# A change to a kernel

A Trainium2 kernel in Tile. Each change is traced through the code before it is run; then its result is given, and at the end why.

## The inputs

From the reference program:

~~~python
D_MODEL = 2048
BATCH = 1
SEQ = 256
DEPTH = 2
MIX_WIDTH = D_MODEL
A_HEAD_DIM = 64
A_WIDTH = 3 * D_MODEL // 8
A_Q_HEADS = A_WIDTH // A_HEAD_DIM
A_KV_HEADS = A_Q_HEADS // 3
A_GROUP = A_Q_HEADS // A_KV_HEADS
A_KV_WIDTH = A_KV_HEADS * A_HEAD_DIM
WINDOW = 128
ATTN_BLOCK = 128
ROPE_THETA = 500000.0
ROT_DIM = A_HEAD_DIM // 4
B_WIDTH = D_MODEL // 4
B_CONV_WIDTH = 31
C_HEAD_DIM = 128
C_HEADS = (MIX_WIDTH - A_WIDTH - B_WIDTH) // C_HEAD_DIM
C_WIDTH = C_HEADS * C_HEAD_DIM
C_CONV_WIDTH = 4
CHUNK = 64
EPS = 1e-6
MAX_POS_OFFSET = 4096
COL_SPLITS = (A_WIDTH, A_KV_WIDTH, A_KV_WIDTH, A_WIDTH,
              2 * B_WIDTH, B_WIDTH,
              3 * C_WIDTH, C_HEADS, C_HEADS, C_WIDTH)
IN_COLS = sum(COL_SPLITS)
kernel_name = "hybrid_swa_conformer_gdn_parallel"
_drawn_inputs = setup_inputs
def setup_inputs(seed: int = 0) -> dict:
    key = jax.random.key(seed)
    ks = jax.random.split(key, 24)
    nrm = jax.random.normal
    x = nrm(ks[0], (BATCH, SEQ, D_MODEL), jnp.float32)
    offset = jax.random.randint(ks[1], (BATCH, 1), 0, MAX_POS_OFFSET, dtype=jnp.int32)
    positions = (offset + jnp.arange(SEQ, dtype=jnp.int32)[None, :]).astype(jnp.int32)
    norm_w = 1.0 + 0.02 * nrm(ks[2], (DEPTH, D_MODEL))
    w_in = nrm(ks[3], (DEPTH, D_MODEL, IN_COLS)) * D_MODEL ** -0.5
    q_norm_w = 1.0 + 0.02 * nrm(ks[4], (DEPTH, A_HEAD_DIM))
    k_norm_w = 1.0 + 0.02 * nrm(ks[5], (DEPTH, A_HEAD_DIM))
    sinks = nrm(ks[6], (DEPTH, A_Q_HEADS))
    b_conv_w = nrm(ks[7], (DEPTH, B_CONV_WIDTH, B_WIDTH)) * B_CONV_WIDTH ** -0.5
    b_conv_b = 0.02 * nrm(ks[8], (DEPTH, B_WIDTH))
    b_ln_w = 1.0 + 0.02 * nrm(ks[9], (DEPTH, B_WIDTH))
    b_ln_b = 0.02 * nrm(ks[10], (DEPTH, B_WIDTH))
    b_pw_w = nrm(ks[11], (DEPTH, B_WIDTH, B_WIDTH)) * B_WIDTH ** -0.5
    b_pw_b = 0.02 * nrm(ks[12], (DEPTH, B_WIDTH))
    c_conv_w = nrm(ks[13], (DEPTH, C_CONV_WIDTH, 3 * C_WIDTH)) * C_CONV_WIDTH ** -0.5
    c_a_log = jnp.log(jax.random.uniform(ks[14], (DEPTH, C_HEADS), minval=1.0, maxval=16.0))
    dt = jnp.exp(jax.random.uniform(ks[15], (DEPTH, C_HEADS),
                                    minval=math.log(1e-3), maxval=math.log(1e-1)))
    c_dt_bias = dt + jnp.log(-jnp.expm1(-dt))
    c_onorm_w = 1.0 + 0.02 * nrm(ks[16], (DEPTH, C_HEAD_DIM))
    w_out = nrm(ks[17], (DEPTH, MIX_WIDTH, D_MODEL)) * MIX_WIDTH ** -0.5
    return {"x": x, "positions": positions, "norm_w": norm_w, "w_in": w_in,
            "q_norm_w": q_norm_w, "k_norm_w": k_norm_w, "sinks": sinks,
            "b_conv_w": b_conv_w, "b_conv_b": b_conv_b, "b_ln_w": b_ln_w,
            "b_ln_b": b_ln_b, "b_pw_w": b_pw_w, "b_pw_b": b_pw_b,
            "c_conv_w": c_conv_w, "c_a_log": c_a_log, "c_dt_bias": c_dt_bias,
            "c_onorm_w": c_onorm_w, "w_out": w_out}
def setup_inputs(seed=0):
    import zlib
    import numpy as np
    out = dict(_drawn_inputs(seed))
    spreads = {}
    factors = {'norm_w': 3.141,
     'q_norm_w': 8.0,
     'k_norm_w': 8.0,
     'sinks': 15.795,
     'b_conv_b': 5.644,
     'b_ln_w': 8.0,
     'b_ln_b': 8.0,
     'b_pw_b': 7.192,
     'c_onorm_w': 5.515}
    for name, (base, spread) in spreads.items():
        noise = np.random.default_rng([zlib.crc32(name.encode()), seed]).standard_normal(out[name].shape)
        drawn = base * np.exp(spread * noise) if base else spread * noise
        out[name] = __import__('jax').numpy.asarray(drawn.astype(out[name].dtype))
    for name, factor in factors.items():
        out[name] = (out[name] * factor).astype(out[name].dtype)
    return out
~~~

## The kernel

This version passes the check below. Parts that the changes do not touch are left out, as marked.

~~~python
import math
from contextlib import ExitStack
import concourse.bass as bass
import concourse.tile as tile
from concourse import mybir
from concourse._compat import with_exitstack
F32 = mybir.dt.float32
F32R = mybir.dt.float32r
I32 = mybir.dt.int32
AF = mybir.ActivationFunctionType
ALU = mybir.AluOpType
AX = mybir.AxisListType
PSUM = bass.MemoryType.PSUM
DRAM = bass.MemoryType.DRAM
P = 128
T = 256
D = 2048
KT = D // P
DEPTH = 2
EPS = 1e-6
HA, HKV, DA = 12, 4, 64
HC, DC = 6, 128
BT = 4
KB = 31
KC = 4
QA0, KA0, VA0, ZA0 = 0, 768, 1024, 1280
UB0, ZB0 = 2048, 3072
QC0, KC0, VC0 = 3584, 4352, 5120
BA0, ZC0 = 5888, 5900
NEG = -1.0e30
MAGIC = 12582912.0
TWO_PI = 2.0 * math.pi
CW1 = 6.28125
CW2 = 0.0019350051879882812
CW3 = TWO_PI - CW1 - CW2
PI_LOW = 3.1415925
INV_FREQ = [500000.0 ** (-(2.0 * j) / 16.0) for j in range(8)]
class Background:
    def __init__(self):
        self.chain, self.fill = [], []
    def pump(self, budget):
        for tasks in (self.chain, self.fill):
            while budget > 0 and tasks:
                try:
                    budget -= next(tasks[0])
                except StopIteration:
                    tasks.pop(0)
    def drain(self):
        self.pump(1e30)
@with_exitstack
def hybrid_trunk(ctx: ExitStack, tc: tile.TileContext, x, positions, norm_w, w_in, q_norm_w,
                 k_norm_w, sinks, b_conv_w, b_conv_b, b_ln_w, b_ln_b, b_pw_w, b_pw_b, c_conv_w,
                 c_a_log, c_dt_bias, c_onorm_w, w_out, out, dbg=None):
    nc = tc.nc
    V, S, G, PE = nc.vector, nc.scalar, nc.gpsimd, nc.tensor
    const = ctx.enter_context(tc.tile_pool(name="const", bufs=1))
    wp = ctx.enter_context(tc.tile_pool(name="wp", bufs=4))
    xp = ctx.enter_context(tc.tile_pool(name="xp", bufs=1))
    mp = ctx.enter_context(tc.tile_pool(name="mp", bufs=1))
    cp = ctx.enter_context(tc.tile_pool(name="cp", bufs=2))
    dp = ctx.enter_context(tc.tile_pool(name="dp", bufs=1, space=DRAM))
    pacc = ctx.enter_context(tc.tile_pool(name="pacc", bufs=3, space=PSUM))
    pmx = ctx.enter_context(tc.tile_pool(name="pmx", bufs=5, space=PSUM))
    uid = [0]
    def nm(s):
        uid[0] += 1
        return f"{s}_{uid[0]}"
    def big(shape, s, dt=F32):
        return mp.tile(shape, dt, tag="big", bufs=NBIG, name=nm(s))
    def mid(shape, s, dt=F32):
        return mp.tile(shape, dt, tag="mid", bufs=NMID, name=nm(s))
    def sml(shape, s, dt=F32):
        return mp.tile(shape, dt, tag="sml", bufs=NSML, name=nm(s))
    def cmp_(shape, s, dt=F32):
        return cp.tile(shape, dt, tag=s, bufs=2, name=nm(s))
    def bank(shape, s):
        return pmx.tile(shape, F32, tag="mx", name=nm(s))
    NBIG, NMID, NSML = 11, 8, 6
    def show(name, ap):
        if dbg is not None and name in dbg:
            nc.sync.dma_start(dbg[name], ap)
    ident = const.tile([P, P], F32, name="ident")
    G.memset(ident, 0.0)
    G.affine_select(out=ident, in_=ident, pattern=[[-1, P]], compare_op=ALU.not_equal, fill=1.0,
                    base=0, channel_multiplier=1)
    ones = const.tile([P, P], F32, name="ones")
    G.memset(ones, 1.0)
    onesr = const.tile([P, P], F32R, name="onesr")
    V.tensor_copy(onesr, ones)
    ucum = const.tile([P, P], F32, name="ucum")
    G.affine_select(out=ucum, in_=ones, pattern=[[1, P]], compare_op=ALU.is_ge, fill=0.0, base=0,
                    channel_multiplier=-1)
    lstr = const.tile([P, P], F32R, name="lstr")
    tmpc = const.tile([P, P], F32, name="tmpc")
    G.affine_select(out=tmpc, in_=ones, pattern=[[-1, P]], compare_op=ALU.is_gt, fill=0.0, base=0,
                    channel_multiplier=1)
    V.tensor_copy(lstr, tmpc)
    mask16 = const.tile([P, 4, 2, 16], F32, name="mask16")
    G.memset(mask16, 0.0)
    G.memset(mask16[:, :, 1, :], 1.0)
    G.affine_select(out=mask16, in_=mask16, pattern=[[-32, 4], [0, 2], [0, 16]],
# ... lines 102 to 104 left out
    amask = const.tile([P, 2, P], F32, name="amask")
# ... lines 106 to 110 left out
    mean_b = const.tile([P, P], F32, name="mean_b")
    G.memset(mean_b, 1.0 / 512.0)
    expo = const.tile([P, 2, 64], F32, name="expo")
    G.memset(expo[:, 0, :], -0.5)
    G.memset(expo[:, 1, :], 0.5)
    def power(dst, src, half, n):
        e = expo[:, half, :n]
        if len(src.shape) == 3:
            e = e.rearrange("p (a b) -> p a b", a=src.shape[1])
        G.tensor_tensor(dst, src, e, ALU.pow)
    prow = const.tile([66, P], F32, name="prow")
    for r0, a, r in ((0, norm_w, 32), (32, b_conv_b, 8), (40, b_ln_w, 8), (48, b_ln_b, 8),
                     (56, b_pw_b, 8), (64, c_onorm_w, 2)):
        S.dma_start(prow[r0:r0 + r, :], a.rearrange("l (k p) -> (l k) p", p=P))
    brow = mid([DEPTH * KB, 512], "brow")
    S.dma_start(brow, b_conv_w.rearrange("l k c -> (l k) c"))
    crow = [big([DEPTH * KC, 9 * P], "crow") for _ in range(2)]
    for i in range(2):
        S.dma_start(crow[i], c_conv_w.rearrange("l k c -> (l k) c")[:, 9 * P * i:9 * P * (i + 1)])
    qkw = const.tile([P, 2, DEPTH, DA], F32, name="qkw")
    S.dma_start(qkw[:, 0], q_norm_w.partition_broadcast(P))
    S.dma_start(qkw[:, 1], k_norm_w.partition_broadcast(P))
    snk = const.tile([P, DEPTH, HA], F32, name="snk")
    S.dma_start(snk, sinks.partition_broadcast(P))
    alog = const.tile([P, DEPTH, HC], F32, name="alog")
    S.dma_start(alog, c_a_log.partition_broadcast(P))
    dtb = const.tile([P, DEPTH, HC], F32, name="dtb")
    S.dma_start(dtb, c_dt_bias.partition_broadcast(P))
    posi = const.tile([P, 2], I32, name="posi")
    S.dma_start(posi, positions.rearrange("o (t p) -> p (o t)", p=P), allow_slow_non_contiguous=True)
    prm = const.tile([P, 66], F32, name="prm")
    cbt = const.tile([P, BT, DEPTH * KB], F32, name="cbt")
    cct = const.tile([P, 18, DEPTH * KC], F32, name="cct")
    def small_params():
        pt = bank([P, 512], "pt")
        PE.transpose(pt[:, :66], prow[:66, :], ident[:66, :66])
        V.tensor_copy(prm, pt[:, :66])
        pt = bank([P, BT, DEPTH * KB], "pt")
        for i in range(BT):
            PE.transpose(pt[:, i, :], brow[:, i * P:(i + 1) * P], ident[:62, :62])
        V.tensor_copy(cbt, pt)
        pt = bank([P, 18, DEPTH * KC], "pt")
        for i in range(18):
            PE.transpose(pt[:, i, :], crow[i // 9][:, (i % 9) * P:(i % 9 + 1) * P], ident[:8, :8])
        V.tensor_copy(cct, pt)
        V.tensor_scalar(prm[:, 40:56], prm[:, 40:56], 0.5, None, ALU.mult)
        V.tensor_scalar(qkw[:, 0], qkw[:, 0], DA ** -0.5, None, ALU.mult)
        S.activation(alog, alog, AF.Exp)
    cs = const.tile([P, 2, 2, 8], F32, name="cs")
    def rope_tables():
# ... lines 161 to 166 left out
        V.tensor_tensor(ang, posf.unsqueeze(2).to_broadcast([P, 2, 8]),
                        invf.unsqueeze(1).to_broadcast([P, 2, 8]), ALU.mult)
        for which, shift in ((0, math.pi / 2), (1, 0.0)):
            n = cmp_([P, 2, 8], "rn")
            r = cmp_([P, 2, 8], "rr")
            V.tensor_scalar(n, ang, 1.0 / TWO_PI, shift / TWO_PI, ALU.mult, ALU.add)
            V.tensor_scalar(n, n, MAGIC, None, ALU.add)
            V.tensor_scalar(n, n, MAGIC, None, ALU.subtract)
            V.scalar_tensor_tensor(r, n, -CW1, ang, ALU.mult, ALU.add)
            V.scalar_tensor_tensor(r, n, -CW2, r, ALU.mult, ALU.add)
            V.scalar_tensor_tensor(r, n, -CW3, r, ALU.mult, ALU.add)
            if shift:
                V.tensor_scalar(r, r, shift, None, ALU.add)
            V.tensor_scalar(r, r, PI_LOW, -PI_LOW, ALU.min, ALU.max)
            S.activation(cs[:, which], r, AF.Sin)
    def stage(parts, n):
        st = wp.tile([P, 8 * 268], F32, tag="st", bufs=3, name=nm("st"))
        v = st[:, :8 * n].rearrange("p (k c) -> p k c", k=8)
        for c0, src in parts:
            nc.sync.dma_start(v[:, :, c0:c0 + src.shape[2]], src)
        return v
    def split(v):
        k, n = v.shape[1], v.shape[2]
        hi = wp.tile([P, 4 * 268], F32R, tag="wh", bufs=4, name=nm("wh"))
        lo = wp.tile([P, 4 * 268], F32R, tag="wl", bufs=4, name=nm("wl"))
        hi = hi[:, :k * n].rearrange("p (k c) -> p k c", k=k)
        lo = lo[:, :k * n].rearrange("p (k c) -> p k c", k=k)
        S.activation(hi, v, AF.Copy)
        V.tensor_tensor(lo, v, hi.bitcast(F32), ALU.subtract)
        return hi, lo
    bg = Background()
    BUD = {"ub": 1.2, "va": 1.3, "c": 0.5, "a": 1.2, "g": 1.2, "out": 1.3}
    ACT_TAPS = 3
    def mm3(acc, wh, wl, ah, al, first, last):
        PE.matmul(acc, wh, ah, start=first, stop=False, skip_group_check=True)
        PE.matmul(acc, wh, al, start=False, stop=False, skip_group_check=True)
        PE.matmul(acc, wl, ah, start=False, stop=last, skip_group_check=True)
    def granules(parts_of):
        for s in range(2):
            v, = [stage(*parts_of(s))]
            for g in range(2):
                yield 8 * s + 4 * g, split(v[:, 4 * g:4 * g + 4, :])
    def channel_block(src, col, act, kind):
        acc = pacc.tile([P, 2, T], F32, tag="acc", name=nm("acc"))
        w = src.rearrange("(k p) c -> p k c", p=P)
        for k0, (hi, lo) in granules(
                lambda s: ([(0, w[:, 8 * s:8 * s + 8, col:col + 256])], 256)):
            for c in range(2):
                cc = slice(c * P, (c + 1) * P)
                for k in range(4):
                    ah, al = act(k0 + k)
                    mm3(acc[:, c, :], hi[:, k, cc], lo[:, k, cc], ah, al,
                        k0 + k == 0 and c == 0, k0 + k == KT - 1)
            bg.pump(BUD[kind])
        return acc
    def token_block(src, cols, act, kind):
        n = sum(b for _, b in cols)
        accs = [pacc.tile([P, 512], F32, tag="acc", name=nm("acc")) for _ in range(2)]
        w = src.rearrange("(k p) c -> p k c", p=P)
        if n <= 268:
            def parts(s):
                r, c0 = [], 0
                for a, b in cols:
                    r.append((c0, w[:, 8 * s:8 * s + 8, a:a + b]))
                    c0 += b
                return r, n
            gr = granules(parts)
            step = 4
        else:
            col = cols[0][0]
            def gen():
                for s in range(4):
                    st = wp.tile([P, 8 * 268], F32, tag="st", bufs=3, name=nm("st"))
                    v = st[:, :2048].rearrange("p (k c) -> p k c", k=4)
                    nc.sync.dma_start(v, w[:, 4 * s:4 * s + 4, col:col + 512])
                    for g in range(2):
                        yield 4 * s + 2 * g, split(v[:, 2 * g:2 * g + 2, :])
            gr = gen()
            step = 2
        for k0, (hi, lo) in gr:
            for k in range(step):
                ah, al = act(k0 + k)
                for tb in range(2):
                    ts = slice(tb * P, (tb + 1) * P)
                    acc = accs[tb][:, :n]
                    f, e = k0 + k == 0, k0 + k == KT - 1
                    PE.matmul(acc, ah[:, ts], hi[:, k, :], start=f, stop=False)
                    PE.matmul(acc, ah[:, ts], lo[:, k, :], start=False, stop=False)
                    PE.matmul(acc, al[:, ts], hi[:, k, :], start=False, stop=e)
            bg.pump(BUD[kind])
        return accs
    xscr = dp.tile([KT // 2, P, 2 * T], F32, name="xscr")
    xh, xl, ssq = {}, {}, {}
    def set_x(l, i, xt):
        nc.sync.dma_start(xscr[i], xt.rearrange("p a t -> p (a t)"))
        for c in range(2):
            k = 2 * i + c
            nw = prm[:, l * KT + k:l * KT + k + 1]
            h = xp.tile([P, T], F32R, tag=f"xh{k}", name=nm("xh"))
            lo = xp.tile([P, T], F32R, tag=f"xl{k}", name=nm("xl"))
            S.activation(h, xt[:, c, :], AF.Copy, scale=nw)
            V.scalar_tensor_tensor(lo, xt[:, c, :], nw, h.bitcast(F32), ALU.mult, ALU.subtract)
            xh[k], xl[k] = h, lo
        sq = mid([P, 2, T], "sq")
        S.activation(sq, xt, AF.Square)
        if i == 0:
            acc = cp.tile([P, 2, T], F32, tag="ssq", bufs=1, name=nm("ssq"))
# ... lines 274 to 277 left out
    def row_of(col, f, name):
        dg = mid([P, 2, P], "dg")
        for tb in range(2):
            V.tensor_scalar(dg[:, tb, :], ident, col[:, tb:tb + 1], f, ALU.mult, ALU.mult)
        ps = bank([P, T], "rowp")
        PE.matmul(ps, ones, dg.rearrange("p a t -> p (a t)"), start=True, stop=True)
        r = cp.tile([P, T], F32, tag=name, bufs=1, name=nm(name)) if name == "hrow" else \
            mid([P, T], name)
        V.tensor_copy(r, ps)
        return r
    def norm_scale(l):
        ps = bank([P, 2], "ssp")
        for tb in range(2):
            for c in range(2):
                PE.matmul(ps[:, tb:tb + 1], ssq[l][:, c, tb * P:(tb + 1) * P], ones[:, 0:1],
                          start=(c == 0), stop=(c == 1))
        m = cmp_([P, 2], "msq")
        V.tensor_scalar(m, ps, 1.0 / D, EPS, ALU.mult, ALU.add)
        rstd = cmp_([P, 2], "rstd")
        power(rstd, m, 0, 2)
        return rstd, row_of(rstd, 0.5, "hrow")
    def bc2(row):
        return row.unsqueeze(1).to_broadcast([P, 2, T])
    def half_silu(dst, hx):
        th = mid([P, 2, T], "th")
        S.activation(th, hx, AF.Tanh)
        V.scalar_tensor_tensor(dst, th, 1.0, hx, ALU.add, ALU.mult)
    def layer(l):
        win, wout = w_in[l], w_out[l]
        act = lambda k: (xh[k], xl[k])
        scale = {}
        def get_scale():
            if not scale:
                scale["rstd"], scale["hrow"] = norm_scale(l)
            return scale["rstd"], scale["hrow"]
        def proj(col, kind):
            acc = channel_block(win, col, act, kind)
            _, hrow = get_scale()
            z = mid([P, 2, T], "z")
            V.tensor_tensor(z, acc, bc2(hrow), ALU.mult)
            return z
        res = {}
        bh = big([P, BT, T], "bh")
        halves = [proj(UB0 + 256 * i, "ub") for i in range(2)]
        for i in range(2):
            g = proj(UB0 + 512 + 256 * i, "ub")
            th = mid([P, 2, T], "th")
            S.activation(th, g, AF.Tanh)
            V.scalar_tensor_tensor(bh[:, 2 * i:2 * i + 2, :], th, 1.0, halves[i], ALU.add,
                                   ALU.mult)
        show(f"bh{l}", bh)
        bg.fill.append(mixer_b(l, bh, res))
        accs = token_block(win, [(VA0, 256), (BA0, 12)], act, "va")
        rstd, hrow = get_scale()
        va = mp.tile([P, 2, HKV, DA], F32, tag="va", bufs=1, name=nm("va"))
        ba = cmp_([P, 2, 2 * HC], "ba")
        for tb in range(2):
            S.activation(va[:, tb].rearrange("p h d -> p (h d)"), accs[tb][:, :256], AF.Copy,
                         scale=rstd[:, tb:tb + 1])
            S.activation(ba[:, tb, :], accs[tb][:, 256:268], AF.Copy, scale=rstd[:, tb:tb + 1])
        beta2, g = c_scalars(l, ba)
        show(f"g{l}", g)
        kT = big([P, HC, T], "ckT")
        ssk = cmp_([P, 2, HC], "ssk")
        ssqq = cmp_([P, 2, HC], "ssqq")
        def conv(ct, z, dst):
            ca = mid([P, 2, T], "ca")
            for c in range(2):
                w = cct[:, ct + c, l * KC:(l + 1) * KC]
                S.activation(ca[:, c, :], z[:, c, :], AF.Copy, scale=w[:, 3:4])
                for s in range(1, 4):
                    V.scalar_tensor_tensor(ca[:, c, s:], z[:, c, :T - s], w[:, 3 - s:4 - s],
                                           ca[:, c, s:], ALU.mult, ALU.add)
            half_silu(dst, ca)
        def sums(src, dst, h0):
            ps = bank([P, 2, 2, DC], "tsum")
            for c in range(2):
                for tb in range(2):
                    PE.transpose(ps[:, c, tb, :], src[:, h0 + c, tb * P:(tb + 1) * P], ident)
            for c in range(2):
                for tb in range(2):
                    junk = cmp_([P, DC], "junk")
                    S.activation(junk, ps[:, c, tb, :], AF.Square,
                                 accum_out=dst[:, tb, h0 + c:h0 + c + 1])
        qs = big([P, 2, HA, DA], "aqs")
        ks = mid([P, 2, HKV, DA], "aks")
        ssa = cmp_([P, 2, HA + HKV], "ssa")
        def qk_block(blk):
            accs = token_block(win, [(512 * blk, 512)], act, "a")
            for tb in range(2):
                r = rstd[:, tb:tb + 1]
                if blk == 0:
                    S.activation(qs[:, tb, 0:8, :].rearrange("p h d -> p (h d)"), accs[tb],
                                 AF.Copy, scale=r)
                else:
                    S.activation(qs[:, tb, 8:12, :].rearrange("p h d -> p (h d)"),
                                 accs[tb][:, :256], AF.Copy, scale=r)
                    S.activation(ks[:, tb].rearrange("p h d -> p (h d)"), accs[tb][:, 256:],
                                 AF.Copy, scale=r)
                sq = mid([P, 8, DA], "asq")
                S.activation(sq.rearrange("p h d -> p (h d)"), accs[tb], AF.Square, scale=r)
                V.tensor_reduce(ssa[:, tb, 8 * blk:8 * blk + 8], sq, AX.X, ALU.add)
        for i in range(3):
            z = proj(KC0 + 256 * i, "c")
            conv(6 + 2 * i, z, kT[:, 2 * i:2 * i + 2, :])
            sums(kT, ssk, 2 * i)
        sk = cmp_([P, 2, HC], "sk")
        V.tensor_scalar(sk, ssk, EPS, None, ALU.add)
        nk = cmp_([P, 2, HC], "nk")
        power(nk, sk, 1, 2 * HC)
        tj = cmp_([P, 2, HC], "tj")
        V.reciprocal(tj, sk)
        V.scalar_tensor_tensor(tj, tj, 0.5, beta2, ALU.mult, ALU.mult)
        qk_block(0)
        qT = big([P, HC, T], "cqT")
        for i in range(3):
            z = proj(QC0 + 256 * i, "c")
            conv(2 * i, z, qT[:, 2 * i:2 * i + 2, :])
            sums(qT, ssqq, 2 * i)
        qk_block(1)
        bg.chain.append(mixer_a(l, qs, ks, va, ssa, res))
        vr = big([P, 2, HC, DC], "cvr")
        for i in range(3):
            z = proj(VC0 + 256 * i, "c")
            vt = mid([P, 2, T], "vt")
            conv(12 + 2 * i, z, vt)
            ps = bank([P, 2, 2, DC], "vtp")
            for c in range(2):
                for tb in range(2):
                    PE.transpose(ps[:, c, tb, :], vt[:, c, tb * P:(tb + 1) * P], ident)
            V.tensor_tensor(
                vr[:, :, 2 * i:2 * i + 2, :].rearrange("p t h d -> p h t d"), ps,
                nk[:, :, 2 * i:2 * i + 2].rearrange("p t h -> p h t").unsqueeze(3)
                .to_broadcast([P, 2, 2, DC]), ALU.mult)
        show(f"kT{l}", kT)
        show(f"qT{l}", qT)
        show(f"vr{l}", vr)
        bg.chain.append(mixer_c(l, qT, kT, vr, tj, g, ssqq, res))
        y = {}
        for key, n, col, k0 in (("a", 6, ZA0, 0), ("b", 4, ZB0, 6), ("c", 6, ZC0, 10)):
            s = big([P, n, T], "s" + key)
            for i in range(n // 2):
                z = proj(col + 256 * i, "g")
                half_silu(s[:, 2 * i:2 * i + 2, :], z)
            bg.fill.append(gated(key, n, k0, s, res, y))
        bg.drain()
        for i in range(KT // 2):
            xt = xp.tile([P, 2, T], F32, tag="xt", bufs=3, name=nm("xt"))
            nc.scalar.dma_start(xt.rearrange("p a t -> p (a t)"), xscr[i])
            acc = channel_block(wout, 256 * i, lambda k: y[k], "out")
            V.tensor_tensor(xt, xt, acc, ALU.add)
            if l + 1 < DEPTH:
                set_x(l + 1, i, xt)
            else:
                ps = bank([P, 2, 2, P], "otp")
                for tb in range(2):
                    for c in range(2):
                        PE.transpose(ps[:, tb, c, :], xt[:, c, tb * P:(tb + 1) * P], ident)
                ot = mid([P, 2, 256], "ot")
                S.activation(ot, ps.rearrange("p t c q -> p t (c q)"), AF.Copy)
                nc.sync.dma_start(
                    out[0].rearrange("(t p) c -> p t c", p=P)[:, :, 256 * i:256 * i + 256], ot)
    def gated(key, n, k0, s, res, y):
        while key not in res:
            bg.chain and bg.pump(0.1)
        o = res.pop(key)
        yh = big([P, n, T], "yh", F32R)
        yl = big([P, n, T], "yl", F32R)
# ... lines 446 to 453 left out
    def mixer_b(l, h, res):
        acc = big([P, BT, T], "bacc")
# ... lines 456 to 474 left out
        show(f"bconv{l}", acc)
        s2 = mid([P, 2, T], "s2")
        V.tensor_tensor(s2, acc[:, 0:2, :], acc[:, 2:4, :], ALU.add)
        mu = bank([P, T], "mu")
# ... lines 479 to 490 left out
        m = cmp_([P, 2], "bvar")
        V.tensor_scalar(m, ps, EPS, None, ALU.add)
        r = cmp_([P, 2], "brs")
        power(r, m, 0, 2)
# ... lines 495 to 512 left out
        for half in range(2):
            st = wp.tile([P, 8 * 268], F32, tag="st", bufs=3, name=nm("st"))
            v = st[:, :1024].rearrange("p (k c) -> p k c", k=4)
            nc.sync.dma_start(v, w[:, :, 256 * half:256 * half + 256])
            wh, wl = split(v)
            ps = bank([P, 2, T], "pwp")
            for c in range(2):
                for k in range(4):
                    cc = slice(c * P, (c + 1) * P)
                    mm3(ps[:, c, :], wh[:, k, cc], wl[:, k, cc], sh[:, k, :], sl[:, k, :],
                        c == 0 and k == 0, k == 3)
            for c in range(2):
# ... lines 525 to 530 left out
    def c_scalars(l, ba):
        beta2 = cmp_([P, 2, HC], "beta2")
        S.activation(beta2, ba[:, :, 0:HC], AF.Tanh, scale=0.5)
        V.tensor_scalar(beta2, beta2, 1.0, None, ALU.add)
        xa = cmp_([P, 2, HC], "xa")
        V.tensor_tensor(xa, ba[:, :, HC:], dtb[:, l].unsqueeze(1).to_broadcast([P, 2, HC]),
# ... lines 537 to 541 left out
        yv = cmp_([P, 2, HC], "ya")
        V.tensor_scalar(yv, u, 1.0, None, ALU.add)
        ln = cmp_([P, 2, HC], "lna")
        S.activation(ln, yv, AF.Ln)
        e = cmp_([P, 2, HC], "ea")
        V.tensor_scalar(e, yv, 1.0, None, ALU.subtract)
        V.tensor_tensor(e, u, e, ALU.subtract)
        ry = cmp_([P, 2, HC], "rya")
# ... lines 550 to 554 left out
        V.scalar_tensor_tensor(g, ln, -1.0, alog[:, l].unsqueeze(1).to_broadcast([P, 2, HC]),
                               ALU.mult, ALU.mult)
        return beta2, g
    def mixer_c(l, qT, kT, vr, tj, g, ssq_, res):
        gh = cmp_([P, 2, HC], "gh", F32R)
# ... lines 560 to 565 left out
        tp = bank([P, HC], "tailp")
        PE.matmul(tp, lstr, gh[:, 0, :], start=True, stop=False)
        PE.matmul(tp, lstr, gl[:, 0, :], start=False, stop=True)
        V.tensor_copy(tail, tp)
        for tb in range(2):
# ... lines 571 to 602 left out
        for h in range(HC):
            ps = bank([P, 2, T], "gram")
            PE.matmul(ps[:, 0, :], kT[:, h, 0:P], kT[:, h, :], start=True, stop=True)
            PE.matmul(ps[:, 1, :], kT[:, h, 0:P], qT[:, h, :], start=True, stop=True)
            V.tensor_tensor(kk0[:, h, :], ps[:, 0, :], e0[:, h, :], ALU.mult)
            V.tensor_tensor(kq0[:, h, :], ps[:, 1, :], e0[:, h, :], ALU.mult)
            yield 0.7
        for h0 in range(0, HC, 2):
            ps = bank([P, 2, 2, P], "gram")
            for h in range(2):
                PE.matmul(ps[:, h, 0, :], kT[:, h0 + h, P:], kT[:, h0 + h, P:], start=True, stop=True)
                PE.matmul(ps[:, h, 1, :], kT[:, h0 + h, P:], qT[:, h0 + h, P:], start=True, stop=True)
            V.tensor_tensor(k1[:, h0:h0 + 2], ps,
                            e1[:, h0:h0 + 2, :].unsqueeze(2).to_broadcast([P, 2, 2, P]), ALU.mult)
# ... lines 617 to 619 left out
        scr = dp.tile([8, 2, HC, 16, 16], F32, tag="scr", bufs=1, name=nm("scr"))
        for b in range(8):
            for tb in range(2):
                bs = slice(16 * b, 16 * b + 16)
                nc.sync.dma_start(scr[b, tb].rearrange("h j i -> j h i"), yd[tb][bs, :, bs])
        yb = sml([96, 16, 16], "yb")
        nc.sync.dma_start(yb.rearrange("p j i -> p (j i)"),
                          scr.rearrange("b t h j i -> (b t h) (j i)"))
        mt = big([P, 2 * HC, P], "mt")
        G.memset(mt, 0.0)
        m16 = sml([P, 2 * HC, 32], "m16")
        G.memset(m16, 0.0)
        bt = big([P, 2 * HC, P], "bt")
        mk = mask16.rearrange("p a b c -> p (a b c)").unsqueeze(1).to_broadcast([P, HC, P])
        for tb in range(2):
            G.tensor_tensor(bt[:, tb * HC:(tb + 1) * HC, :], yd[tb], mk, ALU.mult)
        mb = sml([96, 16, 16], "mb")
        V.memset(mb, 0.0)
        V.memset(mb.rearrange("p j i -> p (j i)")[:, 0:256:17], 1.0)
        yield 0.3
        tmp = sml([96, 256], "tmp")
        for i in range(1, 16):
            t = tmp[:, :i * i].rearrange("p (c j) -> p c j", c=i)
            V.tensor_tensor(t, mb[:, :i, :i].rearrange("p j c -> p c j"),
                            yb[:, :i, i].unsqueeze(1).to_broadcast([96, i, i]), ALU.mult)
            V.tensor_reduce(mb[:, i, :i], t, AX.X, ALU.add, negate=True)
            yield 0.3
        mbt = sml([96, 16, 16], "mbt")
        V.tensor_copy(mbt, mb.rearrange("p j c -> p c j"))
        scr2 = dp.tile([2, 8, 2 * HC, 16, 16], F32, tag="scr2", bufs=1, name=nm("scr2"))
# ... lines 650 to 659 left out
        for u in range(2 * HC):
            PE.matmul(pp[:, u, :], bt[:, u, :], m16[:, u, :], start=True, stop=True)
        p16 = sml([P, 2 * HC, 32], "p16s")
        S.activation(p16, pp, AF.Copy)
        up = bank([P, 2 * HC, 32], "u16")
        for u in range(2 * HC):
            PE.matmul(up[:, u, :], mt[:, u, :], p16[:, u, :], start=True, stop=True)
        m32 = sml([P, 2 * HC, 32], "m32")
        V.tensor_tensor(m32, m16, up, ALU.subtract)
        yield 1.0
# ... lines 670 to 673 left out
        def yt(u, rows, cols):
            return yd[u // HC][rows, u % HC, cols]
        un = sml([P, 2 * HC, 32], "un")
        p32 = sml([P, 2 * HC, 32], "p32")
        ab = [(slice(64 * e, 64 * e + 32), slice(64 * e + 32, 64 * e + 64)) for e in range(2)]
        pps = [bank([P, 2 * HC, 32], "p32p") for _ in range(2)]
        for u in range(2 * HC):
            for (a, b), pp in zip(ab, pps):
                PE.matmul(pp[b, u, :], yt(u, a, b), m32[a, u, :], start=True, stop=True)
        for (a, b), pp in zip(ab, pps):
            S.activation(p32[b], pp[b], AF.Copy)
        ups = [bank([P, 2 * HC, 32], "u32p") for _ in range(2)]
        for u in range(2 * HC):
            for (a, b), up in zip(ab, ups):
                PE.matmul(up[b, u, :], mt[b, u, b], p32[b, u, :], start=True, stop=True)
        for (a, b), up in zip(ab, ups):
            S.activation(un[b], up[b], AF.Copy, scale=-1.0)
# ... lines 691 to 697 left out
        S.activation(m64[32:64, :, 0:32], un[32:64], AF.Copy)
        lo, hi = slice(0, 64), slice(64, 128)
        for g_ in range(2):
            us = slice(g_ * HC, (g_ + 1) * HC)
            pp = bank([P, HC, 64], "p64p")
            for u in range(HC):
                PE.matmul(pp[hi, u, :], yt(g_ * HC + u, lo, hi), m64[:, g_ * HC + u, :],
                          start=True, stop=True)
            S.activation(p64[hi, us, :], pp[hi], AF.Copy)
            up = bank([P, HC, 64], "u64p")
            for u in range(HC):
                PE.matmul(up[lo, u, :], p64[hi, g_ * HC + u, :], mt[hi, g_ * HC + u, hi],
                          start=True, stop=True)
            S.activation(mt[lo, us, hi], up[lo], AF.Copy, scale=-1.0)
            yield 0.3
        show(f"mt{l}", mt)
        z = big([P, 2, HC, DC], "cz")
        sco = cmp_([P, 2, HC], "sco")
        rq = cmp_([P, 2, HC], "rq")
        V.tensor_scalar(rq, ssq_, EPS, None, ALU.add)
        power(rq, rq, 0, 2 * HC)
        V.tensor_scalar(rq, rq, DC ** -0.5, None, ALU.mult)
        os_ = vr
        sso = cmp_([P, 2, HC], "sso")
        for tb in range(2):
            for hh in range(2):
                hs = slice(3 * hh, 3 * hh + 3)
                if tb:
                    ps = bank([P, 3, DC], "cr")
                    for h in range(3):
                        PE.matmul(ps[:, h, :], kk0[:, 3 * hh + h, P:], z[:, 0, 3 * hh + h, :],
                                  start=True, stop=True)
                    V.tensor_tensor(vr[:, 1, hs, :], vr[:, 1, hs, :], ps, ALU.subtract)
                ps = bank([P, 3, DC], "cz")
                for h in range(3):
                    PE.matmul(ps[:, h, :], mt[:, tb * HC + 3 * hh + h, :],
                              vr[:, tb, 3 * hh + h, :], start=True, stop=True)
                S.activation(z[:, tb, hs, :], ps, AF.Copy)
                yield 0.5
            for hh in range(2):
                hs = slice(3 * hh, 3 * hh + 3)
                ps = bank([P, 3, DC], "co")
                for h in range(3):
                    hd = 3 * hh + h
                    if tb == 0:
                        PE.matmul(ps[:, h, :], kq0[:, hd, 0:P], z[:, 0, hd, :], start=True, stop=True)
                    else:
                        PE.matmul(ps[:, h, :], kq0[:, hd, P:], z[:, 0, hd, :], start=True, stop=False)
                        PE.matmul(ps[:, h, :], k1[:, hd, 1, :], z[:, 1, hd, :], start=False, stop=True)
                for h in range(3):
                    junk = cmp_([P, DC], "junk")
# ... lines 749 to 772 left out
    def mixer_a(l, qs, ks, va, ssa, res):
        H = HA + HKV
# ... lines 775 to 787 left out
        for a, n in ((qs, HA), (ks, HKV)):
            x1, x2 = a[:, :, :, 0:8], a[:, :, :, 8:16]
            cb = cs[:, 0].unsqueeze(2).to_broadcast([P, 2, n, 8])
            sb = cs[:, 1].unsqueeze(2).to_broadcast([P, 2, n, 8])
            t = mid([P, 2, n, 8], "rt1")
            t2 = mid([P, 2, n, 8], "rt2")
            G.tensor_tensor(t, x2, sb, ALU.mult)
            G.tensor_tensor(t2, x1, sb, ALU.mult)
# ... lines 796 to 805 left out
        for src, dst, n in ((qs, qT, HA // 2), (kd, kT, HKV)):
            v = src.rearrange("p t a d -> p t (a d)") if src is qs else \
                src.rearrange("p t h a d -> p t (h a d)")
            for i0 in range(0, n, 2):
                ps = bank([P, 2, T], "qkt")
                for i in range(2):
                    for tb in range(2):
                        PE.transpose(ps[:, i, tb * P:(tb + 1) * P],
                                     v[:, tb, (i0 + i) * P:(i0 + i + 1) * P], ident)
                S.activation(dst[:, i0:i0 + 2, :], ps, AF.Copy)
                yield 0.2
        mx = cmp_([P, HA, 2], "amx")
        nm_ = cmp_([P, HA, 2], "anm")
        den = cmp_([P, HA, 2], "aden")
        ex = cmp_([P, HA, 2], "aex")
        am = amask.rearrange("p a b -> p (a b)")
        o = big([P, HA // 2, T], "oa")
        for pr in range(HA // 2):
            s2 = []
            for r in range(2):
                h = 2 * pr + r
                kv = h // 3
                rs = slice(64 * r, 64 * r + 64)
                ps = bank([P, 384], "sc")
                PE.matmul(ps[:, 0:P], qT[rs, pr, 0:P], kT[rs, kv, 0:P], start=True, stop=True)
                PE.matmul(ps[:, P:], qT[rs, pr, P:], kT[rs, kv, :], start=True, stop=True)
                s = mid([P, 384], "sm")
                sk = snk[:, l, h:h + 1]
                V.tensor_tensor_reduce(s[:, 0:P], ps[:, 0:P], amask[:, 1, :], 1.0, sk, ALU.add,
                                       ALU.max, mx[:, h, 0:1])
                V.tensor_tensor_reduce(s[:, P:], ps[:, P:], am, 1.0, sk, ALU.add, ALU.max,
                                       mx[:, h, 1:2])
                s2.append(s)
                yield 0.8
            hs = slice(2 * pr, 2 * pr + 2)
            V.tensor_scalar(nm_[:, hs, :], mx[:, hs, :], -1.0, None, ALU.mult)
            V.tensor_tensor(ex[:, hs, :], nm_[:, hs, :],
                            snk[:, l, hs].unsqueeze(2).to_broadcast([P, 2, 2]), ALU.add)
            S.activation(ex[:, hs, :], ex[:, hs, :], AF.Exp)
            for r in range(2):
                h = 2 * pr + r
                for b, seg in ((0, slice(0, P)), (1, slice(P, 384))):
                    S.activation(s2[r][:, seg], s2[r][:, seg], AF.Exp, bias=nm_[:, h, b:b + 1],
                                 accum_out=den[:, h, b:b + 1])
            V.tensor_tensor(den[:, hs, :], den[:, hs, :], ex[:, hs, :], ALU.add)
            V.reciprocal(den[:, hs, :], den[:, hs, :])
            op = bank([P, T], "ov")
            for r in range(2):
                h = 2 * pr + r
                kv = h // 3
                s = s2[r]
                for b, seg in ((0, slice(0, P)), (1, slice(P, 384))):
                    S.activation(s[:, seg], s[:, seg], AF.Copy, scale=den[:, h, b:b + 1])
                ps = bank([P, 3, P], "ptp")
                for j in range(3):
                    PE.transpose(ps[:, j, :], s[:, j * P:(j + 1) * P], ident)
                pt = mid([P, 3, P], "pts")
                S.activation(pt, ps, AF.Copy)
                rs = slice(64 * r, 64 * r + 64)
                PE.matmul(op[rs, 0:P], va[:, 0, kv, :], pt[:, 0, :], start=True, stop=True)
                PE.matmul(op[rs, P:], va[:, 0, kv, :], pt[:, 1, :], start=True, stop=False)
                PE.matmul(op[rs, P:], va[:, 1, kv, :], pt[:, 2, :], start=False, stop=True)
                yield 0.8
            S.activation(o[:, pr, :], op, AF.Copy)
        show(f"oa{l}", o)
        res["a"] = o
    small_params()
    rope_tables()
    xv = x[0].rearrange("(t p) c -> p t c", p=P)
    for j in range(4):
        xc = big([P, 2, 512], "xc")
        nc.sync.dma_start(xc, xv[:, :, 512 * j:512 * j + 512])
        for c0 in range(2):
            ps = bank([P, 2, T], "xtp")
            for c in range(2):
                for tb in range(2):
                    q = (2 * c0 + c) * P
                    PE.transpose(ps[:, c, tb * P:(tb + 1) * P], xc[:, tb, q:q + P], ident)
            xt = big([P, 2, T], "xt0")
            V.tensor_copy(xt, ps)
# ... lines 886 to 888 left out
_INS = ['x', 'positions', 'norm_w', 'w_in', 'q_norm_w', 'k_norm_w', 'sinks', 'b_conv_w', 'b_conv_b',
        'b_ln_w', 'b_ln_b', 'b_pw_w', 'b_pw_b', 'c_conv_w', 'c_a_log', 'c_dt_bias', 'c_onorm_w',
        'w_out']
_OUTS = [((1, T, D), 'float32')]
def kernel(**inputs):
# ... lines 894 to 900 left out
    for name in _INS:
        a = _np.ascontiguousarray(inputs[name])
        arrays[f"in_{name}_dram"] = a
        args.append(nc.dram_tensor(f"in_{name}_dram", a.shape, _mybir.dt.from_np(a.dtype), kind="ExternalInput").ap())
    for i, (shape, dtype) in enumerate(_OUTS):
        dt = _mybir.dt.from_np(_np.dtype(dtype))
        args.append(nc.dram_tensor(f"out_{i}_dram", shape, dt, kind="ExternalOutput").ap())
    with _tile.TileContext(nc) as tc:
        hybrid_trunk(tc, *args)
    r = _run(nc, [arrays], core_ids=[0])
    got = tuple(r.results[0][f"out_{i}_dram"] for i in range(len(_OUTS)))
    return got[0]
~~~

## The check

Each version is built for the chip and then run in the instruction-level simulator with its race detector on. The run must end, and the outputs must be finite and agree with the reference within bounds. A version can fail by a data race, a semaphore race, a deadlock, NaN or inf, wrong values, a read of memory that it has not written, or a refusal by the build. The simulator fills memory that was never written with NaN and refuses most reads of bytes that still belong to an earlier tile. Tile gives a tile its slot at its first write; tiles of one tag take their slots in the order in which the code first writes them, while other ready work may be reordered; a deadlock over slots is found when the kernel is built.

## Change 1, to the kernel above

~~~diff
--- before.py
+++ after.py
@@ -69,13 +69,15 @@
         return mp.tile(shape, dt, tag="big", bufs=NBIG, name=nm(s))
     def mid(shape, s, dt=F32):
         return mp.tile(shape, dt, tag="mid", bufs=NMID, name=nm(s))
+    def prj(shape, s, dt=F32):
+        return mp.tile(shape, dt, tag=s, bufs=2, name=nm(s))
     def sml(shape, s, dt=F32):
         return mp.tile(shape, dt, tag="sml", bufs=NSML, name=nm(s))
     def cmp_(shape, s, dt=F32):
         return cp.tile(shape, dt, tag=s, bufs=2, name=nm(s))
     def bank(shape, s):
         return pmx.tile(shape, F32, tag="mx", name=nm(s))
-    NBIG, NMID, NSML = 11, 8, 6
+    NBIG, NMID, NSML, WB = 10, 4, 9, 3
     def show(name, ap):
         if dbg is not None and name in dbg:
             nc.sync.dma_start(dbg[name], ap)
@@ -187,8 +189,8 @@
         return v
     def split(v):
         k, n = v.shape[1], v.shape[2]
-        hi = wp.tile([P, 4 * 268], F32R, tag="wh", bufs=4, name=nm("wh"))
-        lo = wp.tile([P, 4 * 268], F32R, tag="wl", bufs=4, name=nm("wl"))
+        hi = wp.tile([P, 4 * 268], F32R, tag="wh", bufs=WB, name=nm("wh"))
+        lo = wp.tile([P, 4 * 268], F32R, tag="wl", bufs=WB, name=nm("wl"))
         hi = hi[:, :k * n].rearrange("p (k c) -> p k c", k=k)
         lo = lo[:, :k * n].rearrange("p (k c) -> p k c", k=k)
         S.activation(hi, v, AF.Copy)
@@ -299,7 +301,7 @@
     def bc2(row):
         return row.unsqueeze(1).to_broadcast([P, 2, T])
     def half_silu(dst, hx):
-        th = mid([P, 2, T], "th")
+        th = prj([P, 2, T], "th")
         S.activation(th, hx, AF.Tanh)
         V.scalar_tensor_tensor(dst, th, 1.0, hx, ALU.add, ALU.mult)
     def layer(l):
@@ -313,7 +315,7 @@
         def proj(col, kind):
             acc = channel_block(win, col, act, kind)
             _, hrow = get_scale()
-            z = mid([P, 2, T], "z")
+            z = prj([P, 2, T], "z")
             V.tensor_tensor(z, acc, bc2(hrow), ALU.mult)
             return z
         res = {}
@@ -321,7 +323,7 @@
         halves = [proj(UB0 + 256 * i, "ub") for i in range(2)]
         for i in range(2):
             g = proj(UB0 + 512 + 256 * i, "ub")
-            th = mid([P, 2, T], "th")
+            th = prj([P, 2, T], "th")
             S.activation(th, g, AF.Tanh)
             V.scalar_tensor_tensor(bh[:, 2 * i:2 * i + 2, :], th, 1.0, halves[i], ALU.add,
                                    ALU.mult)
@@ -341,7 +343,7 @@
         ssk = cmp_([P, 2, HC], "ssk")
         ssqq = cmp_([P, 2, HC], "ssqq")
         def conv(ct, z, dst):
-            ca = mid([P, 2, T], "ca")
+            ca = prj([P, 2, T], "ca")
             for c in range(2):
                 w = cct[:, ct + c, l * KC:(l + 1) * KC]
                 S.activation(ca[:, c, :], z[:, c, :], AF.Copy, scale=w[:, 3:4])
@@ -829,7 +831,7 @@
                 ps = bank([P, 384], "sc")
                 PE.matmul(ps[:, 0:P], qT[rs, pr, 0:P], kT[rs, kv, 0:P], start=True, stop=True)
                 PE.matmul(ps[:, P:], qT[rs, pr, P:], kT[rs, kv, :], start=True, stop=True)
-                s = mid([P, 384], "sm")
+                s = sml([P, 384], "sm")
                 sk = snk[:, l, h:h + 1]
                 V.tensor_tensor_reduce(s[:, 0:P], ps[:, 0:P], amask[:, 1, :], 1.0, sk, ALU.add,
                                        ALU.max, mx[:, h, 0:1])
@@ -859,7 +861,7 @@
                 ps = bank([P, 3, P], "ptp")
                 for j in range(3):
                     PE.transpose(ps[:, j, :], s[:, j * P:(j + 1) * P], ident)
-                pt = mid([P, 3, P], "pts")
+                pt = sml([P, 3, P], "pts")
                 S.activation(pt, ps, AF.Copy)
                 rs = slice(64 * r, 64 * r + 64)
                 PE.matmul(op[rs, 0:P], va[:, 0, kv, :], pt[:, 0, :], start=True, stop=True)
~~~

### Trace

Step 1. The hunks, in order.
- Hunk 1a adds `prj`, an `mp` tile whose tag is its name, with `bufs=2`.
- Hunk 1b changes `NBIG` 11 to 10, `NMID` 8 to 4 and `NSML` 6 to 9, and adds `WB = 3`.
- Hunk 2 gives tags `wh` and `wl` in `split` three slots instead of four.
- Hunk 3 moves `th` in `half_silu` from `mid` to tag `th`, two slots.
- Hunk 4 moves `z` in `proj` from `mid` to tag `z`, two slots, shape `[P, 2, T]`.
- Hunk 5 moves `th` in the `ub` loop to tag `th`.
- Hunk 6 moves `ca` in `conv` to tag `ca`, two slots.
- Hunk 7 moves `s` ("sm", `[P, 384]`) in `mixer_a` from `mid` to `sml`.
- Hunk 8 moves `pt` ("pts", `[P, 3, P]`) in `mixer_a` from `mid` to `sml`.

No PSUM bank, semaphore or index is touched. No instruction is added or removed.

Step 2. Names. `WB` is assigned in the body of `hybrid_trunk` before any call of `split`, so the closure finds it. `prj` passes `tag=s`, so "z", "th" and "ca" are three separate tags. The C-mixer's `z = big([P, 2, HC, DC], "cz")` stays in tag `big`. All moved tiles are fp32 in SBUF as before, so each operand stays legal for ScalarE, VectorE and the PE.

Step 3. Space, per partition.
- `big`: the largest printed tile is 6·256·4 = 6144 B, for example `kT`. One slot fewer saves 6144 B.
- `mid`: the largest printed tile is 2048 B. Four slots fewer save 8192 B.
- `sml`: "sm" and "pts" are 384·4 = 1536 B. `m16` is 12·32·4 = 1536 B, so the slot size holds. Three more slots cost 4608 B.
- `z`, `th`, `ca`: 3 tags × 2 slots × 2048 B = 12288 B more.
- `wh`, `wl`: 4·268·4 = 4288 B each, one slot fewer each, saving 8576 B.

Net: −6144 − 8192 + 4608 + 12288 − 8576 = −6016 B. On the printed shapes the footprint shrinks, and space is not the fault.

Step 4. Tags `wh` and `wl` with three slots. Is a fourth granule needed while three are still held? In `channel_block`, granule g is written by `S.activation(hi, v, AF.Copy)` and read by the `mm3` calls directly below. The generator splits granule g+1 only on the next trip. Each pair is therefore written and fully read before the next pair is traced. In `mixer_b`, `wh, wl = split(v)` is followed by its `mm3` loop with no printed `yield` between them. A granule's readers never need a later granule, so three slots close no cycle.

Step 5. Tag `z` with two slots, at the start of `layer(0)`. The lines are:
`halves = [proj(UB0 + 256 * i, "ub") for i in range(2)]`
`g = proj(UB0 + 512 + 256 * i, "ub")`
`S.activation(th, g, AF.Tanh)`
`V.scalar_tensor_tensor(bh[:, 2 * i:2 * i + 2, :], th, 1.0, halves[i], ALU.add, ALU.mult)`
Each `proj` writes its tile with `V.tensor_tensor(z, acc, bc2(hrow), ALU.mult)`.
- Call 1, column 2048: z1 = `halves[0]` takes slot 0.
- Call 2, column 2304: z2 = `halves[1]` takes slot 1.
- Call 3, trip i = 0, column 2560: z3 = `g` needs a slot at its first write.

Does either slot come free before z3 is written? z1 has one reader, the `scalar_tensor_tensor` of trip 0. It reads `th`, and `th` is written by `S.activation(th, g, AF.Tanh)`, which reads z3. So the release of z1 depends on the write of z3.

z2 has one reader, the `scalar_tensor_tensor` of trip 1. It needs the `th` of z4 (column 2816). Tiles of one tag are first written in code order, so z4 follows z3, and z4 also needs a slot.

Both slots are held by tiles whose last reads lie downstream of z3. Three `z` tiles must be live at once and the tag has two slots. Before the change they drew on the eight `mid` slots. The cycle is z3 write → `th` → read of z1 → release of slot 0 → z3 write. It is a cycle of data dependences plus slots, so no reordering of other ready work breaks it.

Step 6. Could background work alter this? `bg.fill.append(mixer_b(l, bh, res))` comes after the loop. In layer 0 both `bg.chain` and `bg.fill` are empty during these four projections, so `bg.pump` does nothing. `prj` with tag "z" is called only from `proj`. The finding rests wholly on printed lines.

Step 7. The later uses of `z`. In the K, Q and V loops, `z = proj(...)` is consumed by `conv` on the same trip, for i = 0, 1, 2. In the gate loop it is consumed by `half_silu` at once. One tile is held per trip, and the second slot serves the next. These loops would be sound with two slots.

Step 8. Tags `th` and `ca`. `th` is written by the Tanh and read by the next VectorE line, then released. `ca` is written by `S.activation(ca[:, c, :], z[:, c, :], AF.Copy, scale=w[:, 3:4])` over all T columns, before the taps read `ca[:, c, s:]`. It is then read in `half_silu`, which takes one `th`. Each tag has at most one tile whose release needs further allocation, and that allocation is in another tag. Calls of `half_silu` from inside `mixer_b` may lie in lines left out and are not judged.

Step 9. Tag `sml` with nine slots. Per head pair, `mixer_a` holds two "sm" tiles in `s2` and one "pts": three slots. `op` stays in PSUM. `mixer_a` precedes `mixer_c` in `bg.chain`, and `pump` runs `tasks[0]` to its end first, so their `sml` tiles are traced one after the other. `mixer_c` passed with six slots, and three were added for the three new holders. "pts" is written whole by `S.activation(pt, ps, AF.Copy)` before the matmuls read it. Both segments of `s` are written by the two `tensor_tensor_reduce` lines before the Exp. Nothing printed makes this tag short.

Step 10. Tag `mid` with four slots. Long holders in the printed code are `brow` until `small_params`, and `ks` from `qk_block(1)` until `mixer_a` has used it. Short holders include `asq`, `vt`, `dg`, `sq`, `ot`, `s2`, `rt1` and `rt2`. `ks` with `rt1` and `rt2` makes three, and `s2` of `mixer_b` could make four. The deciding lines of `mixer_a` and `mixer_b` are left out, so the peak cannot be counted.

Step 11. Tag `big` with ten slots. Printed holders late in a layer include `qT`, `kT`, `vr`, `mt`, `bt`, `cz`, `oa`, the three gate tiles and the `yh`/`yl` pairs. Their releases and further allocations lie partly in lines left out of `gated` and of the C-mixer. A shortage here would be another slot deadlock, arising later in the layer than the one in step 5.

Step 12. Weighing. The fault in step 5 is certain on every schedule: the third `z` tile of layer 0 cannot get a slot, because both holders wait on its result. The shortages in steps 10 and 11 are only possible, come later, and are of the same kind. Space shrinks, and no operand, race or unwritten read is introduced. A deadlock over slots is found when the kernel is built, so the forecast is a deadlock reported at build, on tag `z` at the first `g = proj(...)` of layer 0.

Verdict before the run: it deadlocks (chance of passing: 2 in 100).

### Result

The version deadlocked.

~~~text
DeadlockException: Deadlock detected!
Tile xt_728_5031 (needed by I-5032, InstDMACopy from kernel.py::428) is waiting for a slot of tag 'xt' of pool 'xp' (bufs=3); all of that tag's slots are held by xt_676_4634, xt_694_4767, xt_711_4899.
Tile z_117_739 (needed by I-740, InstTensorTensor from kernel.py::319) is waiting for a slot of tag 'z' of pool 'mp' (bufs=2); all of that tag's slots are held by z_105_620, z_93_501.
Tile acc_133_867 (needed by I-878, InstMatmult from kernel.py::255) is waiting for a slot of tag 'acc' of pool 'pacc' (bufs=3); all of that tag's slots are held by acc_106_622, acc_119_744, acc_132_866.
Tile wh_145_983 (needed by I-985, InstActivation from kernel.py::196) is waiting for a slot of tag 'wh' of pool 'wp' (bufs=3); all of that tag's slots are held by wh_135_871, wh_139_911, wh_142_946.
Tile st_185_1207 (needed by I-1208, InstDMACopy from kernel.py::188) is waiting for a slot of tag 'st' of pool 'wp' (bufs=3); all of that tag's slots are held by st_141_943, st_165_1051, st_170_1113.
If the tiles on a line above must be live at the same time, raise bufs= for their tag or give some of them another tag.
  line 910, in kernel: with _tile.TileContext(nc) as tc:
~~~

## Trying a fix

Step 5 found this: `z_117_739` is its z3, refused while `z_93_501` and `z_105_620`, the two `halves`, hold both slots of tag 'z'. The other waits likely follow. A repair must supply a third `z` slot; `th` and `ca` need only two.

~~~diff
--- before.py
+++ after.py
@@ -316,5 +316,5 @@
             acc = channel_block(win, col, act, kind)
             _, hrow = get_scale()
-            z = prj([P, 2, T], "z")
+            z = mp.tile([P, 2, T], F32, tag="z", bufs=3, name=nm("z"))
             V.tensor_tensor(z, acc, bc2(hrow), ALU.mult)
             return z
~~~

With three slots z3 is written, trip 0 then frees `halves[0]`, and z4 takes that slot while `halves[1]` waits. The extra slot costs 2048 B, leaving the footprint 3968 B below the passing kernel on the printed shapes. The main risk is a hidden shortage of the ten `big` or four `mid` slots later in the layer, whose peaks rest on left-out lines. Chance of passing: 62 in 100.

The patched version passed the check.

The run confirms that a third `z` slot ends the cycle and that the other counts of change 1 suffice beside it; the patched version was not run on a chip. The patch cures the fault and gives up 2048 B of the saving. One reading in the forecast is unsupported: "z4 takes that slot". Tanh is the last reader of `g`, so z3's slot comes free before that of `halves[0]`, and nothing printed shows which of the two z4 takes. The sentence "A repair must supply a third `z` slot" is too strict: the message also allows another tag for some of the tiles, such as the two `halves`.

## Why change 1 failed

The rule comes from the message: tiles of one tag that must be live at the same time need that many slots, or some of them another tag. Before the change the two `halves` and `g` drew on the eight slots of `mid`, which left room for all three. `bufs=2` took that room away.

On a chip. The build stops while the instructions are being ordered, so no program exists and nothing reaches a chip.

The trace in hindsight. Step 5 decided it, and step 6 holds too: no background work could alter the finding. Step 8 left only the possible calls of `half_silu` from `mixer_b` unjudged; steps 10 and 11 rested partly on left-out lines and gave no finding. The patched version keeps `NBIG, NMID, NSML, WB = 10, 4, 9, 3` and passes, so the shortages that steps 10 and 11 held possible do not arise with the third `z` slot alone. The `wh` line in the message does not overturn step 4: the patched version keeps three `wh` slots.

To carry over. When a tile moves from a shared tag to its own tag with few slots, look at every call site for results that are still to be read after later calls, and count how many must be live before the first one's last reader can run.
